# A change to a kernel

A Trainium2 kernel in raw Bass. Each change is traced through the code before it is run; then its result is given, and at the end why.

## The inputs

From the reference program:

~~~python
D_MODEL = 1024
BATCH = 1
SEQ = 1024
DEPTH = 1
DEC_BATCH = 1
DEC_SEQ = 64
PAST_LEN = 512
CHUNK = 64
HEAD_DIM = 64
A_HEADS = 8
A_KV = 2
IDX_HEADS = 4
IDX_DIM = 64
TOPK_MAX = 256
Q_BLOCK = 128
B_HEADS = 8
B_KV = 2
WINDOW = 128
W_CHUNKS = WINDOW // CHUNK
A_WIDTH = A_HEADS * HEAD_DIM
B_WIDTH = B_HEADS * HEAD_DIM
N_BUCKETS = 32
MAX_DISTANCE = 1024
EPS = 1e-6
NEG = -1e30
COL_NAMES = ('a_q', 'a_k', 'a_v', 'a_z', 'i_q', 'i_k', 'i_w', 'b_q', 'b_k', 'b_v', 'b_z', 'g_a', 'g_b')
COL_SIZES = (A_WIDTH, A_KV * HEAD_DIM, A_KV * HEAD_DIM, A_WIDTH, IDX_HEADS * IDX_DIM, IDX_DIM, IDX_HEADS,
             B_WIDTH, B_KV * HEAD_DIM, B_KV * HEAD_DIM, B_WIDTH, D_MODEL, D_MODEL)
IN_WIDTH = sum(COL_SIZES)
kernel_name = 'hybrid_dsa_swa_stream_step'
_drawn_inputs = setup_inputs
def setup_inputs(seed: int = 0) -> dict:
    key = jax.random.key(seed)
    ks = jax.random.split(key, 22)
    f32 = jnp.float32
    def nrm(k, shape, s=1.0):
        return s * jax.random.normal(k, shape, f32)
    wc = min(WINDOW, PAST_LEN)
    return {
        'x_prompt': nrm(ks[0], (BATCH, SEQ, D_MODEL)),
        'x_sample': nrm(ks[1], (DEC_BATCH, DEC_SEQ, D_MODEL)),
        'cache_a_k': nrm(ks[2], (DEPTH, DEC_BATCH, PAST_LEN, A_KV, HEAD_DIM)),
        'cache_a_v': nrm(ks[3], (DEPTH, DEC_BATCH, PAST_LEN, A_KV, HEAD_DIM)),
        'cache_a_ik': nrm(ks[4], (DEPTH, DEC_BATCH, PAST_LEN, IDX_DIM)),
        'cache_b_k': nrm(ks[5], (DEPTH, DEC_BATCH, wc, B_KV, HEAD_DIM)),
        'cache_b_v': nrm(ks[6], (DEPTH, DEC_BATCH, wc, B_KV, HEAD_DIM)),
        'c_prompt': nrm(ks[7], (BATCH, D_MODEL)),
        'c_sample': nrm(ks[8], (DEC_BATCH, D_MODEL)),
        'norm_g': 1.0 + nrm(ks[9], (DEPTH, D_MODEL), 0.05),
        'w_ada': nrm(ks[10], (DEPTH, D_MODEL, 3 * D_MODEL), 0.5 * D_MODEL ** -0.5),
        'b_ada': nrm(ks[11], (DEPTH, 3 * D_MODEL), 0.01),
        'w_in': nrm(ks[12], (DEPTH, D_MODEL, IN_WIDTH), D_MODEL ** -0.5),
        'a_q_norm': 1.0 + nrm(ks[13], (DEPTH, HEAD_DIM), 0.05),
        'a_k_norm': 1.0 + nrm(ks[14], (DEPTH, HEAD_DIM), 0.05),
        'b_q_norm': 1.0 + nrm(ks[15], (DEPTH, HEAD_DIM), 0.05),
        'b_k_norm': 1.0 + nrm(ks[16], (DEPTH, HEAD_DIM), 0.05),
        'b_sinks': nrm(ks[17], (DEPTH, B_HEADS)),
        'rel_bias': nrm(ks[18], (N_BUCKETS, A_HEADS + B_HEADS), 0.5),
        'w_oa': nrm(ks[19], (DEPTH, A_WIDTH, D_MODEL), A_WIDTH ** -0.5),
        'w_ob': nrm(ks[20], (DEPTH, B_WIDTH, D_MODEL), B_WIDTH ** -0.5),
        'w_out': nrm(ks[21], (DEPTH, D_MODEL, D_MODEL), D_MODEL ** -0.5),
    }
def setup_inputs(seed=0):
    import zlib
    import numpy as np
    out = dict(_drawn_inputs(seed))
    spreads = {}
    factors = {'cache_a_k': 5.068,
     'cache_a_v': 3.998,
     'cache_a_ik': 4.492,
     'b_ada': 4.099,
     'a_q_norm': 8.0,
     'b_q_norm': 43.38,
     'b_sinks': 64.0,
     'rel_bias': 6.302}
    for name, (base, spread) in spreads.items():
        noise = np.random.default_rng([zlib.crc32(name.encode()), seed]).standard_normal(out[name].shape)
        drawn = base * np.exp(spread * noise) if base else spread * noise
        out[name] = jnp.asarray(drawn.astype(out[name].dtype))
    for name, factor in factors.items():
        out[name] = (out[name] * factor).astype(out[name].dtype)
    return out
~~~

## The kernel

This version passes the check below. Parts that the changes do not touch are left out, as marked.

~~~python
import concourse.bass as bass
from concourse import mybir
from contextlib import ExitStack
F32 = mybir.dt.float32
F32R = mybir.dt.float32r
BF16 = mybir.dt.bfloat16
I32 = mybir.dt.int32
ALU = mybir.AluOpType
ACT = mybir.ActivationFunctionType
AX = mybir.AxisListType
D = 1024
KD = D // 128
SEQ, DEC, PAST, WIN = 1024, 64, 512, 128
TOK = SEQ + DEC
NT = SEQ // 128 + 1
SAMPLE = NT - 1
HD = 64
CHUNK = 64
IDX_W = 4 * HD + HD + 4
NAT_W = 1536
CW = 512
GROUPS = [(0, 384), (384, 384), (768, 320)]
NEG_BIG = 1e30
TAKEN = -3.0e38
KSEL, KSEL_S = 256, (PAST + DEC) // 4
BIAS_L = 1151
EPS = 1e-6
SBUF0 = 16512
def rows_of(t):
    return DEC if t == SAMPLE else 128
def keys_of(t):
    return PAST + DEC if t == SAMPLE else 128 * (t + 1)
def keys_b(t):
    return WIN + DEC if t == SAMPLE else (128 if t == 0 else 256)
def build_program(nc, t):
    ctx = ExitStack()
    with ctx:
        def at(name, shape, dt, offset):
            return nc.alloc_sbuf_tensor_at(name, shape, dt, offset=SBUF0 + offset)
        def sem(name):
            return ctx.enter_context(nc.semaphore(name))
        PS = ctx.enter_context(nc.psum_tensor("PS", [128, 8, 512], F32))
        def bank(b):
            return PS[:, b, :]
        HH = at("HH", [128, KD, TOK], F32R, 0)
        HL = at("HL", [128, KD, TOK], F32R, 34816)
        WB = 69632
        WH = [at(f"WH{i}", [128, KD, CW], F32R, WB + 32768 * i) for i in range(2)]
        WL = [at(f"WL{i}", [128, KD, CW], F32R, WB + 32768 * i + 16384) for i in range(2)]
        RAW = at("RAW", [128, 4, CW], F32, WB + 65536)
        XB = WB + 65536 + 8192
        XT = at("XT", [128, KD, TOK], F32, XB)
        IQT = at("IQT", [128, 4, TOK], F32R, XB)
        IKT = at("IKT", [128, 2, SEQ], F32R, XB + 17408)
        IKTS = at("IKTS", [128, 2, PAST + DEC], F32R, XB + 25600)
        STG2 = at("STG2", [128, 2, CW], F32, XB + 30208)
        STG = at("STG", [128, 3, CW], F32, XB)
        ZS = at("ZS", [128, 2, 384], F32, XB + 6144)
        ZC = at("ZC", [128, 2, 384], F32, XB + 9216)
        MASK = at("MASK", [128, 5184], BF16, XB + 24448)
        SCB = XB + 34816
        SC = at("SC", [128, 4800], F32, SCB)
        SM = SCB + 19200
        XNAT = [at(f"XN{i}", [128, D], F32, WB + 4096 * i) for i in range(8)] + \
               [at("XN8", [128, D], F32, 61440)]
        WADA = [at(f"WADA{k}", [128, 3 * D], F32, 12288 * k) for k in range(5)] + \
               [at(f"WADA{k}", [128, 3 * D], F32, WB + 32768 + 12288 * (k - 5)) for k in (5, 6)] + \
               [at("WADA7", [128, 3 * D], F32, SCB)]
        ONEH = at("ONEH", [32, BIAS_L], F32, WB + 32768 + 24576)
        BV = at("BV", [16, BIAS_L], F32, SCB + 12288)
        SQJ = at("SQJ", [128, D], F32, 65536)
        MROW = at("MROW", [2, 2 * D], F32, 61440)
        MROWG = at("MROWG", [2, D], F32, WB + 32768 + 24576)
        off = [SM]
        def small(name, shape, dt=F32):
            n = 1
            for s in shape[1:]:
                n *= s
            n *= 2 if dt == BF16 else 4
            h = at(name, shape, dt, off[0])
            off[0] += (n + 31) // 32 * 32
            return h
        IDF = small("IDF", [128, 128])
        IDR = small("IDR", [128, 128], F32R)
        IDB = small("IDB", [128, 128], BF16)
        GAM = small("GAM", [128, 4, HD])
        SINK = small("SINK", [128, 8])
        NSINK = small("NSINK", [128, 8])
        CS = small("CS", [128, KD, 2])
        CG = small("CG", [128, KD, 2])
        CSIL = small("CSIL", [128, KD, 2])
        NG = small("NG", [128, KD])
        BADA = small("BADA", [128, 24])
        RELB = small("RELB", [32, 16])
        MOD = small("MOD", [128, 24, 2])
        SCL = small("SCL", [128, KD, 2])
        SS = small("SS", [128, NT])
        RV = small("RV", [128, NT])
        RI = small("RI", [128, NT], I32)
        RT = small("RT", [128, NT])
        RY = small("RY", [128, NT])
        IW = small("IW", [128, NT, 4])
        GROW = small("GROW", [16, 128])
        M8 = small("M8", [128, 2, 8])
        NM = small("NM", [128, 2, 8])
        DEN = small("DEN", [128, 2, 8])
        ES = small("ES", [128, 2, 8])
        SD = small("SD", [128, 8])
        RDEN = small("RDEN", [128, 8])
        IN2 = [at(f"IN{i}", [128, 6, 2, HD], F32R, off[0] + 3072 * i) for i in range(2)]
        NIDX = at("NIDX", [128, 2, IDX_W], F32, off[0] + 6144)
        CIK = at("CIK", [128, 4, HD], F32, off[0] + 6144 + 2624)
        SSQ = at("SSQ", [128, NT * 20], F32, off[0] + 9792)
        RVQ = at("RVQ", [128, NT * 20], F32, off[0])
        RIQ = at("RIQ", [128, NT * 20], I32, off[0] + 768)
        RTQ = at("RTQ", [128, NT * 20], F32, off[0] + 1536)
        RYQ = at("RYQ", [128, NT * 20], F32, XB + 23552)
        assert SBUF0 + off[0] + 9792 + 720 <= 229344, off[0]
        BTA = at("BTA", [128, 8, 1024], F32, 0)
        BTB = at("BTB", [128, 8, 256], F32, 32768)
        KTA = at("KTA", [128, 2, 2, SEQ], F32R, 40960)
        KTAS = at("KTAS", [128, 2, 2, PAST + DEC], F32R, 57344)
        QKV = at("QKV", [128, 2, NAT_W], F32, WB)
        QS = at("QS", [128, 16, 2, HD], F32R, WB + 12288)
        KS = at("KS", [128, 4, 4, HD], F32R, WB + 20480)
        QT = [at("QT0", [128, 16, 128], F32R, WB + 24576), at("QT1", [128, 16, 128], F32R, WB + 65536)]
        BT0 = at("BT0", [128, 8, 128], F32, WB + 65536)
        VA0 = at("VA0", [128, 128], F32, SCB + 18432)
        KTB = at("KTB", [128, 2, 2, SEQ], F32R, 102400)
        KTBS = at("KTBS", [128, 2, 2, WIN + DEC], F32R, 118784)
        VA = at("VA", [128, 8, 128], F32, 121856)
        VAS = at("VAS", [128, 5, 128], F32, 125952)
        VB = at("VB", [128, 8, 128], F32, 128512)
        VBS = at("VBS", [128, 2, 128], F32, 132608)
        XNB = at("XNB", [128, 20, HD], F32, XB + 6144)
        XG = at("XG", [128, 20, HD], F32, XB + 12288)
        LG = [at("LG0", [128, 1024], F32, XB), at("LG1", [128, 1024], F32, XB + 17408)]
        ATTN = [at("ATTN0", [128, 512], F32, XB + 4096), at("ATTN1", [128, 512], F32, 67584)]
        PB = [at("PB0", [128, 1024], F32, SCB), at("PB1", [128, 1024], F32, SCB + 4096), at("PB2", [128, 1024], F32, off[0] + 4096)]
        ZT = at("ZT", [128, 4, 128], F32, XB + 21504)
        PT = at("PT", [128, 2, 1024], F32, SCB + 8192)
        KSC = at("KSC", [128, 2, 4, HD], F32R, SCB + 16384)
        ATS = at("ATS", [128, 2, 4, 128], F32, off[0])
        CK = at("CK", [128, 5, 128], F32, off[0] + 8192)
        ZH = at("ZH", [128, KD, TOK], F32R, 0)
        ZL = at("ZL", [128, KD, TOK], F32R, 34816)
        MH = at("MH", [128, KD, TOK], F32R, 69632)
        ML = at("ML", [128, KD, TOK], F32R, 104448)
        ZST = [at(f"ZST{g}", [128, KD, GROUPS[g][1]], F32, (WB, WB + 12288, 122880)[g]) for g in range(3)]
        WOH = [at("WOH0", [128, KD, 128], F32R, 135168), at("WOH1", [128, KD, 128], F32R, XB)]
        WOL = [at("WOL0", [128, KD, 128], F32R, 139264), at("WOL1", [128, KD, 128], F32R, XB + 4096)]
        ORAW = at("ORAW", [128, 2, KD, 128], F32, XB + 8192)
        GT = at("GT", [128, 3, 2, 384], F32, XB + 16384)
        TM = at("TM", [128, 2, 3, 384], F32, XB + 25600)
        GATE = at("GATE", [128, 2, D], F32, SCB)
        YW = 256
        NYC = D // YW
        UH = [at("UH0", [128, KD, YW], F32R, SCB + 8192)] + \
             [at(f"UH{i}", [128, KD, YW], F32R, 16384 * (i - 1)) for i in range(1, NYC)]
        UL = [at("UL0", [128, KD, YW], F32R, off[0])] + \
             [at(f"UL{i}", [128, KD, YW], F32R, 16384 * (i - 1) + 8192) for i in range(1, NYC)]
        UQ = [at("UQ0", [128, 2, YW], F32, SCB + 16384), at("UQ1", [128, 2, YW], F32, off[0] + 8192)]
        URAW = [at(f"URAW{i}", [128, KD, YW], F32, XB + 8192 * i) for i in range(2)]
        XR = at("XR", [128, 3, YW], F32, 57344)
        YT = at("YT", [128, 3, YW], F32, 57344 + 3072)
        YO = at("YO", [128, 3, YW], F32, 57344 + 6144)
        snat = nc.dram_tensor("snat", [TOK, NAT_W], F32).ap()
        gz = nc.dram_tensor("gz", [3 * D, TOK], F32).ap()
        attd = nc.dram_tensor("attd", [D, TOK], F32).ap()
        btad = nc.dram_tensor("btad", [128, 8, 1024], F32).ap()
        btbd = nc.dram_tensor("btbd", [128, 8, 256], F32).ap()
        bvd = nc.dram_tensor("bvd", [16, BIAS_L], F32).ap()
        gated = nc.dram_tensor("gated", [2 * KD, 128], F32).ap()
# ... lines 174 to 196 left out
        gated_out = sem("gated_out")
# ... lines 198 to 249 left out
        uq_in = [sem(f"uq_in{i}") for i in range(2)]
# ... lines 251 to 254 left out
        ow_lo = sem("ow_lo")
# ... lines 256 to 259 left out
        m_lo = sem("m_lo")
        gate_in = sem("gate_in")
        uraw_in = [sem(f"uraw_in{i}") for i in range(2)]
        u_hi = sem("u_hi")
        u_lo = sem("u_lo")
# ... lines 265 to 268 left out
        y_out = [sem(f"y_out{i}") for i in range(3)]
        SOFF = {}
        o = 0
        for tt in range(2, NT):
            SOFF[tt] = o
            o += keys_of(tt)
        MOFF = {}
        o = 0
        for tt in range(NT):
            MOFF[tt] = o
            o += keys_of(tt)
        PARTS = [(0, 256), (256, 640), (640, TOK)]
        def tcols(tt):
            return slice(128 * tt, 128 * tt + rows_of(tt))
        CHUNKS = [("idx", 0, IDX_W)]
# ... lines 284 to 286 left out
        NCH = len(CHUNKS)
        PIECES = []
# ... lines 289 to 293 left out
        NP = len(PIECES)
        PEND = [len([1 for c, _, _ in PIECES if c <= e]) for e in range(NCH)]
        ZP = [p for p, (c, j, w) in enumerate(PIECES) if w[0] == "z"]
        NAT0 = 4
        STG_Q = [p - NT for p in range(NP)]
        NST = [len([q for q in STG_Q if q >= 0 and q % 3 == i]) for i in range(3)]
        W_FIRST = 4
        def ibank(i):
            return (0, 1, 4, 5)[i] if i < NAT0 else 0
        def pbank(p):
            return (1, 1, 1, 1, 1, 0, 1, 0, 1)[p] if p < NT else (p - 7) % 4
        ITEMS = NT + PAST // 128
        EARLY_ROUNDS = 8
        SCORED = [tt for tt in range(2, NT)]
        SHEADS = [(tt, h) for tt in SCORED for h in range(4)]
        UNITS = [(tt, br, h) for tt in range(NT) for br in range(2) for h in range(8)]
        NU = len(UNITS)
        OPROJ = [(0, 0), (0, 1), (1, 0), (1, 1), (0, 2), (1, 2)] + [(j, g) for j in range(2, KD) for g in range(3)]
        def unit_keys(u):
            tt, br, _ = UNITS[u]
            return keys_b(tt) if br else keys_of(tt)
        S0, S1 = -23, NU + 9
        TP = {s: [] for s in range(S0, S1)}
# ... lines 317 to 320 left out
        for tt in range(NT):
# ... lines 322 to 330 left out
        TQ = [(s, x) for s in range(S0, S1) for x in TP[s]]
        TIDX = {x: q for q, (_, x) in enumerate(TQ)}
        EARLY_T = 4
        assert all(TQ[n][1] == ("Q", 0, n) for n in range(EARLY_T))
        PREP0 = {16 * (tt - 1): tt for tt in range(NT)}
        CACHE_STEP = {16 * (2 + i): i for i in range(5)}
        LOAD_AT, NORM_AT, SPLIT_AT = -7, -5, 2
        def prep(s, after):
            return PREP0.get(s - after)
        def k_stores(tt):
            return tt + 1 + (tt >= SAMPLE - 1) + (tt >= SAMPLE)
        EV = []
# ... lines 343 to 349 left out
        def evacs(q):
            return EV[:q + 1].count("V"), EV[:q + 1].count("S")
        def wait_evacs(eng, q):
            v, a = evacs(q)
            if v:
                eng.wait_ge(tev_dve, v)
            if a:
                eng.wait_ge(tev_act, a)
        def wait_evac(eng, q):
            eng.wait_ge(tev_dve if EV[q] == "V" else tev_act, evacs(q)[EV[q] == "S"])
        def last_t(u):
            return TIDX[("P", u, (unit_keys(u) + 511) // 512 - 1)]
# ... lines 362 to 399 left out
        def rsqrt_chain(link, out, ss, v, i, tmp, scale):
            link(nc.vector.tensor_scalar(v, ss, scale, EPS, ALU.mult, ALU.add))
            link(nc.vector.tensor_scalar(i, v.bitcast(I32), 1, None, ALU.arith_shift_right))
            link(nc.vector.tensor_scalar(i, i, -1.0, float(0x5F3759DF), ALU.mult, ALU.add))
            for step in range(3):
                y = out if step else i.bitcast(F32)
                link(nc.vector.tensor_tensor(tmp, y, y, ALU.mult))
                link(nc.vector.tensor_tensor(tmp, tmp, v, ALU.mult))
                link(nc.vector.tensor_scalar(tmp, tmp, -0.5, 1.5, ALU.mult, ALU.add))
                link(nc.vector.tensor_tensor(out, y, tmp, ALU.mult))
        w_all_v = t["w_all"].rearrange("(k p) n -> p k n", p=128)
        N_SMALL = 7
        block = ctx.enter_context(nc.Block())
        @block.sync
        def _(sp):
            def raw_load(n):
                c, k = n // KD, n % KD
                if c >= NCH:
                    return
                if n >= 4:
                    sp.wait_ge(lo_done, n - 3)
                _, c0, cw = CHUNKS[c]
                sp.dma_start(RAW[:, n % 4, 0:cw], w_all_v[:, k, c0:c0 + cw]).then_inc(raw_in[n % 4], 16)
            def wada_load(k):
                sp.dma_start(WADA[k][:], t["w_ada"][128 * k:128 * (k + 1), :]).then_inc(wada_in[k], 16)
            def xn_load(tt):
                src = t["x_sample"] if tt == SAMPLE else t["x_prompt"][tcols(tt), :]
                sp.dma_start(XNAT[tt][0:rows_of(tt), :], src).then_inc(x_in[tt], 16)
# ... lines 428 to 521 left out
            def o_load(j):
                if j >= KD:
                    return
                if j >= 2:
                    sp.wait_ge(ow_lo, j - 1)
                sp.dma_start(ORAW[:, j % 2, :, :], wo_v[:, :, 128 * j:128 * (j + 1)]).then_inc(oraw_in[j % 2], 16)
            def z_load(g):
                for i in range(2):
                    sp.wait_ge(att_out[i], 16 * min(3 * (g + 1), NT))
                g0, gn = GROUPS[g]
                sp.dma_start(ZST[g][:], att_v[:, :, g0:g0 + gn]).then_inc(z_in[g], 16)
            def g_load(i):
                j, g = OPROJ[i]
                g0, gn = GROUPS[g]
                for b in range(2):
                    sp.dma_start(GT[:, i % 3, b, 0:gn], gz[D * (1 + b) + 128 * j:D * (1 + b) + 128 * (j + 1), g0:g0 + gn]).then_inc(g_in[i % 3], 16)
            def early_loads():
                sp.wait_ge(qs_lo, NT)
                sp.wait_ge(tr_pe, TIDX[("K", SAMPLE, 1)] + 1)
                sp.wait_ge(k_out, 16 * k_stores(SAMPLE))
                sp.wait_ge(xn4_ready, NT)
                z_load(0)
                z_load(1)
                for j in range(2):
                    o_load(j)
            for s in range(S0, S1):
# ... lines 548 to 555 left out
                if tt is not None and tt >= 2:
                    sp.wait_ge(xg_ready, tt - 1)
                    sp.dma_start(QKV[0:rows_of(tt), tt % 2, :], snat[tcols(tt), :]).then_inc(qkv_in[tt % 2], 16)
                if s % 8 == 0 and 8 <= s < NU + 8:
                    g = s // 8 - 1
                    if g >= 1:
                        wait_evac(sp, TIDX[("A", (g - 1) // 2, (g - 1) % 2)])
                    sp.dma_start(ZT[:, :, 0:rows_of(g // 2)],
                                 gz[512 * (g % 2):512 * (g % 2) + 512, tcols(g // 2)].rearrange("(b p) n -> p b n", p=128)).then_inc(zt_in, 16)
                tt = prep(s, SPLIT_AT)
                if tt is not None:
# ... lines 567 to 583 left out
            for i in range(3 * KD):
# ... lines 585 to 589 left out
                if i == 6:
                    sp.wait_ge(gated_out, 16)
                    for b in range(2):
                        sp.dma_start(GATE[:, b, :], bass.AP(gated.tensor, 128 * b, [[0, 128], [256, KD], [1, 128]])).then_inc(gate_in, 16)
                if g == 2:
                    o_load(j + 2)
                if g == 1 and 2 <= j < 6:
                    q = j - 2
                    if q >= 2:
                        sp.wait_ge(u_lo, 2 * (q - 1))
                    sp.dma_start(UQ[q % 2][:], wout_v[:, 2 * q:2 * q + 2, 0:YW]).then_inc(uq_in[q % 2], 16)
            sp.wait_ge(o_pe, 3 * KD)
            def u_load(c):
                if c >= 3:
                    sp.wait_ge(u_lo, KD * (c - 1))
                sp.dma_start(URAW[c % 2][:], wout_v[:, :, YW * c:YW * (c + 1)]).then_inc(uraw_in[c % 2], 16)
            def x_load(i):
                if i >= NYC * NT:
                    return
                c, tt = i // NT, i % NT
                if i >= 3:
                    sp.wait_ge(y_add, i - 2)
                src = t["x_sample"] if tt == SAMPLE else t["x_prompt"][tcols(tt), :]
                sp.dma_start(XR[0:rows_of(tt), i % 3, :], src[:, YW * c:YW * (c + 1)]).then_inc(xr_in[i % 3], 16)
            for i in range(3):
                x_load(i)
            u_load(1)
            u_load(2)
            for i in range(NYC * NT):
                c, tt = i // NT, i % NT
                if i == NT + 4:
                    u_load(3)
                x_load(i + 3)
                sp.wait_ge(y_add, i + 1)
                dst = t["y_sample"] if tt == SAMPLE else t["y_prompt"][tcols(tt), :]
                sp.dma_start(dst[:, YW * c:YW * (c + 1)], YO[0:rows_of(tt), i % 3, :]).then_inc(y_out[i % 3], 16)
            for i in range(3):
                sp.wait_ge(y_out[i], 16 * NYC * NT // 3)
# ... lines 628 to 631 left out
        def u_low(pool, c):
            for k in range(KD):
                pool.wait_ge(u_hi, KD * c + k + 1)
                nc.gpsimd.tensor_tensor(UL[c][:, k, :], URAW[c % 2][:, k, :], UH[c][:, k, :].bitcast(F32), ALU.subtract).then_inc(u_lo, 1)
        @block.gpsimd
        def _(pool):
            def w_lo(n):
                c, k = n // KD, n % KD
                if c >= NCH:
                    return
                cw = CHUNKS[c][2]
                pool.wait_ge(hi_done, n + 1)
                nc.gpsimd.tensor_tensor(WL[c % 2][:, k, 0:cw], RAW[:, n % 4, 0:cw],
                                        WH[c % 2][:, k, 0:cw].bitcast(F32), ALU.subtract).then_inc(lo_done, 1)
            for n in range(KD):
                w_lo(n)
            pool.wait_ge(mod_pe, 1)
            for n in range(KD, KD + W_FIRST):
                w_lo(n)
            for i in range(ITEMS):
                slot = IN2[i % 2]
                r = rows_of(i) if i < NT else 128
                pool.wait_ge(idx_hi, i + 1)
                if i < NT:
                    nc.gpsimd.tensor_tensor(slot[0:r, 0:4, 1, :], NIDX[0:r, i % 2, 0:256].rearrange("p (h d) -> p h d", h=4),
# ... lines 657 to 668 left out
            for p, (c, j, w) in enumerate(PIECES):
                if c == 1:
                    continue
                if w[0] == "z":
                    z = ZP.index(p)
                    q = STG_Q[p]
                    gn = GROUPS[w[2]][1]
                    pool.wait_ge(piece_ev, p + 1)
                    pool.wait_ge(stg_out[q % 3], 16 * (q // 3))
                    nc.gpsimd.tensor_tensor(STG[:, q % 3, 0:gn], ZS[:, z % 2, 0:gn], ZC[:, z % 2, 0:gn], ALU.mult).then_inc(z_pool, 1)
                if j < KD:
                    w_lo(KD * (c + 1) + j)
            pool.wait_ge(z_pool, len(ZP))
            pool.wait_ge(rms_ready, 1)
            for s in range(S0, S1):
                tt = prep(s, NORM_AT)
                if tt is not None:
                    r = rows_of(tt)
                    q = QKV[0:r, tt % 2, :]
                    pool.wait_ge(qkv_in[tt % 2], 16 * (tt // 2 + 1))
                    for g, (c0, h0, n) in enumerate(((0, 0, 8), (512, 8, 2), (768, 10, 8), (1280, 18, 2))):
                        last = nc.gpsimd.tensor_tensor(
                            XG[0:r, h0:h0 + n, :], q[:, c0:c0 + 64 * n].rearrange("p (h d) -> p h d", h=n),
                            GAM[0:r, g:g + 1, :].broadcast_to([r, n, HD]), ALU.mult)
                    last.then_inc(xg_ready, 1)
                    pool.wait_ge(xg_ready, tt + 1)
                    if tt >= 1:
                        pool.wait_ge(k_out, 16 * k_stores(tt - 1))
                        pool.wait_ge(qs_lo, tt)
                    nc.gpsimd.tensor_tensor(XNB[0:r, :, :], XG[0:r, :, :],
                                            RYQ[0:r, 20 * tt:20 * tt + 20].unsqueeze(2).broadcast_to([r, 20, HD]), ALU.mult).then_inc(xn4_ready, 1)
                tt = prep(s, SPLIT_AT)
                if tt is not None:
                    r = rows_of(tt)
                    pool.wait_ge(qs_hi, tt + 1)
                    for br in range(2):
                        nc.gpsimd.tensor_tensor(QS[0:r, 8 * br:8 * br + 8, 1, :], XNB[0:r, 10 * br:10 * br + 8, :],
# ... lines 706 to 711 left out
                if s in CACHE_STEP:
                    i = CACHE_STEP[s]
                    pool.wait_ge(cache_hi, i + 1)
                    for b in range(2):
                        last = nc.gpsimd.tensor_tensor(KSC[:, :, 2 + b, :], CK[:, i, :].rearrange("p (h d) -> p h d", h=2),
                                                       KSC[:, :, 0, :].bitcast(F32), ALU.subtract)
                    last.then_inc(cache_lo, 1)
            for j in range(2):
                pool.wait_ge(ow_hi, j + 1)
                nc.gpsimd.tensor_tensor(WOL[j % 2][:], ORAW[:, j % 2, :, :], WOH[j % 2][:].bitcast(F32), ALU.subtract).then_inc(ow_lo, 1)
            for i in range(3 * KD):
                j, g = OPROJ[i]
                g0, gn = GROUPS[g]
                pool.wait_ge(m_hi, i + 1)
                nc.gpsimd.tensor_tensor(ML[:, j, g0:g0 + gn], TM[:, i % 2, 2, 0:gn], MH[:, j, g0:g0 + gn].bitcast(F32), ALU.subtract).then_inc(m_lo, 1)
                if g == 2 and j + 2 < KD:
                    pool.wait_ge(ow_hi, j + 3)
                    nc.gpsimd.tensor_tensor(WOL[j % 2][:], ORAW[:, j % 2, :, :], WOH[j % 2][:].bitcast(F32), ALU.subtract).then_inc(ow_lo, 1)
                if g == 1 and 2 <= j < 6:
                    q = j - 2
                    pool.wait_ge(u_hi, 2 * (q + 1))
                    nc.gpsimd.tensor_tensor(UL[0][:, 2 * q:2 * q + 2, :], UQ[q % 2][:], UH[0][:, 2 * q:2 * q + 2, :].bitcast(F32), ALU.subtract).then_inc(u_lo, 2)
            u_low(pool, 1)
            for i in range(NYC * NT):
                c, tt = i // NT, i % NT
                if tt == 4 and c + 2 < NYC:
                    u_low(pool, c + 2)
                r = rows_of(tt)
                pool.wait_ge(y_mul, i + 1)
                pool.wait_ge(xr_in[i % 3], 16 * (i // 3 + 1))
                if i >= 3:
                    pool.wait_ge(y_out[i % 3], 16 * (i // 3))
                nc.gpsimd.tensor_tensor(YO[0:r, i % 3, :], YT[0:r, i % 3, :], XR[0:r, i % 3, :], ALU.add).then_inc(y_add, 1)
        @block.scalar
        def _(act):
            def w_hi(n):
                c, k = n // KD, n % KD
                if c >= NCH:
                    return
                cw = CHUNKS[c][2]
                act.wait_ge(raw_in[n % 4], 16 * (n // 4 + 1))
                if k == 0 and c == 2:
                    act.wait_ge(idx_pe, NT)
                if k == 0 and c >= 3:
                    act.wait_ge(piece_pe, PEND[c - 2])
                nc.scalar.activation(WH[c % 2][:, k, 0:cw], RAW[:, n % 4, 0:cw], ACT.Copy).then_inc(hi_done, 1)
            act.wait_ge(c_in, 16)
            nc.scalar.activation(CG[:], CS[:], ACT.Sigmoid).then_inc(c_sig, 1)
            for q in range(2 * NT):
# ... lines 761 to 763 left out
                nc.scalar.activation(XT[:, 4 * half:4 * half + 4, tcols(tt)],
                                     bank(q % 2).rearrange("p (k n) -> p k n", k=4)[:, :, 0:r], ACT.Copy).then_inc(xt_evac, 1)
            for n in range(KD):
                w_hi(n)
            act.wait_ge(ada_done, 1)
            nc.scalar.copy(MROW[:, D:2 * D], PS[0:2, 4:6, :].rearrange("p b n -> p (b n)")).then_inc(mrow_act, 1)
            def idx_out(i):
                r = rows_of(i)
                act.wait_ge(idx_pe, i + 1)
                if i >= 2:
                    act.wait_ge(ik_out[i % 2], 16 * (i // 2))
                    act.wait_ge(idx_lo, i - 1)
                nc.scalar.activation(NIDX[0:r, i % 2, :], bank(ibank(i))[0:r, 0:IDX_W], ACT.Copy).then_inc(idx_evac, 1)
            for part, (a, b) in enumerate(PARTS):
                if part == 2:
                    idx_out(0)
                for k in range(KD):
                    act.wait_ge(h_ready, KD * part + k + 1)
                    nc.scalar.activation(HH[:, k, a:b], XT[:, k, a:b], ACT.Copy).then_inc(hh_done, 1)
                    if part == 1:
                        w_hi(KD + k)
            def relus(tt):
                for h in range(4):
                    n = SHEADS.index((tt, h))
                    r, nk = rows_of(tt), keys_of(tt)
                    act.wait_ge(score_pe, n + 1)
                    v = PS[0:r, 4 + 2 * (n % 2):6 + 2 * (n % 2), :].rearrange("p b n -> p (b n)")[:, 0:nk]
                    nc.scalar.activation(v, v, ACT.Relu, scale=HD ** -0.5 * 0.5).then_inc(relu_done, 1)
            def nat_evac(c, j, p):
                r = rows_of(j)
                dst = STG2[0:r, p % 2, :] if c == 1 else STG[0:r, STG_Q[p] % 3, :]
                if c == 1 and p >= 2:
                    act.wait_ge(stg2_out[p % 2], 16 * (p // 2))
                nc.scalar.activation(dst, bank(pbank(p))[0:r, :], ACT.Copy).then_inc(nat_copied, 1)
                act.wait_ge(nat_copied, p + 1)
                blocks = [b for b in range(8) if (8 * (c - 1) + b) % 12 < 10]
# ... lines 800 to 805 left out
            for i in range(ITEMS + 1):
# ... lines 807 to 811 left out
                if NT <= i < ITEMS:
                    act.wait_ge(idx_t, i - 1)
                    act.wait_ge(cik_in, 16)
                    nc.scalar.activation(IN2[i % 2][:, 4, 0, :], CIK[:, i - NT, :], ACT.Copy)
                    nc.scalar.activation(IN2[i % 2][:, 4, 1, :], CIK[:, i - NT, :], ACT.Copy).then_inc(idx_hi, 1)
                if NT <= i < ITEMS:
                    for n in range(2):
# ... lines 819 to 837 left out
            def high_parts(tt):
                r = rows_of(tt)
                act.wait_ge(xn4_ready, tt + 1)
                if tt >= 1:
                    act.wait_ge(tr_pe, TIDX[("K", tt - 1, 1)] + 1)
                    act.wait_ge(qs_lo, tt)
                for b in range(2):
                    nc.scalar.activation(QS[0:r, 8 * b:8 * b + 8, 0, :], XNB[0:r, 10 * b:10 * b + 8, :], ACT.Copy)
                    for d in range(2):
                        last = nc.scalar.activation(KS[0:r, 2 * b:2 * b + 2, d, :], XNB[0:r, 10 * b + 8:10 * b + 10, :], ACT.Copy)
                last.then_inc(qs_hi, 1)
            def bias_table(j):
                if j < 4:
                    cols, dst, first = slice(256 * j, 256 * j + 256), btad, 127 + 256 * j
                else:
                    cols, dst, first = slice(0, 256), btbd, 8 * BIAS_L + 895
                act.wait_ge(bvd_out, 16)
                nc.scalar.dma_start(dst[:, :, cols].rearrange("p h j -> h p j"),
                                    bass.AP(bvd.tensor, first, [[BIAS_L, 8], [-1, 128], [1, 256]])).then_inc(bias_out, 16)
# ... lines 857 to 883 left out
            def attention_high(g, half):
                g0, gn = GROUPS[g]
                act.wait_ge(z_in[g], 16)
                ks = slice(4 * half, 4 * half + 4)
                nc.scalar.activation(ZH[:, ks, g0:g0 + gn], ZST[g][:, ks, :], ACT.Copy).then_inc(az_hi, 1)
            for s in range(S0, S1):
                if s == 0:
# ... lines 891 to 906 left out
                if s == NU - 3:
                    act.wait_ge(oraw_in[0], 16)
                    act.wait_ge(qk_pe, NU - 16)
                    nc.scalar.activation(WOH[0][:], ORAW[:, 0, :, :], ACT.Copy).then_inc(ow_hi, 1)
                if s in (NU - 1, NU + 1):
                    act.wait_ge(min_done, NU - 8)
# ... lines 913 to 931 left out
            act.wait_ge(oraw_in[1], 16)
            nc.scalar.activation(WOH[1][:], ORAW[:, 1, :, :], ACT.Copy).then_inc(ow_hi, 1)
            for i in range(3 * KD):
                j, g = OPROJ[i]
                g0, gn = GROUPS[g]
                act.wait_ge(m_dve, i + 1)
                nc.scalar.activation(MH[:, j, g0:g0 + gn], TM[:, i % 2, 2, 0:gn], ACT.Copy).then_inc(m_hi, 1)
                if i == 1:
                    for half in range(2):
                        attention_high(2, half)
                if g == 2 and j + 2 < KD:
                    act.wait_ge(oraw_in[j % 2], 16 * (j // 2 + 2))
                    act.wait_ge(o_pe, i + 1)
                    nc.scalar.activation(WOH[j % 2][:], ORAW[:, j % 2, :, :], ACT.Copy).then_inc(ow_hi, 1)
                if g == 1 and 2 <= j < 6:
                    q = j - 2
                    act.wait_ge(uq_in[q % 2], 16 * (q // 2 + 1))
                    nc.scalar.activation(UH[0][:, 2 * q:2 * q + 2, :], UQ[q % 2][:], ACT.Copy).then_inc(u_hi, 2)
            for c in range(1, NYC):
                act.wait_ge(uraw_in[c % 2], 16 * ((c + 1) // 2))
                for k in range(KD):
                    nc.scalar.activation(UH[c][:, k, :], URAW[c % 2][:, k, :], ACT.Copy).then_inc(u_hi, 1)
        @block.vector
        def _(dve):
            V = nc.vector
            steps = [0]
            def link(ins):
                steps[0] += 1
                ins.then_inc(dve_step, 1)
                dve.wait_ge(dve_step, steps[0])
# ... lines 962 to 995 left out
            def h_low(part, k):
                a, b = PARTS[part]
                dve.wait_ge(hh_done, KD * part + k + 1)
                V.tensor_tensor(HL[:, k, a:b], XT[:, k, a:b], HH[:, k, a:b].bitcast(F32), ALU.subtract).then_inc(hl_done, 1)
            def idx_high(i):
                r = rows_of(i)
                slot = IN2[i % 2]
                if i >= 2:
                    dve.wait_ge(idx_t, i - 1)
                dve.wait_ge(idx_evac, i + 1)
                V.tensor_copy(slot[0:r, 0:4, 0, :], NIDX[0:r, i % 2, 0:256].rearrange("p (h d) -> p h d", h=4))
                V.tensor_copy(IW[0:r, i, :], NIDX[0:r, i % 2, 320:324])
                V.tensor_copy(slot[0:r, 4, :, :], NIDX[0:r, i % 2, 256:320].unsqueeze(1).broadcast_to([r, 2, HD])).then_inc(idx_hi, 1)
# ... lines 1009 to 1057 left out
            def mask(tt):
                r, nk = rows_of(tt), keys_of(tt)
                V.tensor_scalar(MASK[0:r, MOFF[tt]:MOFF[tt] + nk], SC[0:r, SOFF[tt]:SOFF[tt] + nk],
                                -2.0e38, NEG_BIG, ALU.is_gt, ALU.mult).then_inc(mask_done, 1)
# ... lines 1062 to 1084 left out
            def attention_low(q):
                g, ks = q // 2, slice(4 * (q % 2), 4 * (q % 2) + 4)
                g0, gn = GROUPS[g]
                dve.wait_ge(az_hi, q + 1)
                V.tensor_tensor(ZL[:, ks, g0:g0 + gn], ZST[g][:, ks, :], ZH[:, ks, g0:g0 + gn].bitcast(F32), ALU.subtract).then_inc(az_lo, 1)
# ... lines 1090 to 1151 left out
            for i in range(3 * KD):
# ... lines 1153 to 1156 left out
                if i >= 2:
                    dve.wait_ge(m_lo, i - 1)
                V.tensor_tensor(TM[:, i % 2, 0, 0:gn], bank(2 * (i % 2))[:, 0:gn], GT[:, i % 3, 0, 0:gn], ALU.mult)
                link(V.tensor_tensor(TM[:, i % 2, 1, 0:gn], bank(2 * (i % 2) + 1)[:, 0:gn], GT[:, i % 3, 1, 0:gn], ALU.mult))
                V.tensor_tensor(TM[:, i % 2, 2, 0:gn], TM[:, i % 2, 0, 0:gn], TM[:, i % 2, 1, 0:gn], ALU.add).then_inc(m_dve, 1)
                if i == 1:
                    for q in range(4, 6):
                        attention_low(q)
            dve.wait_ge(gate_in, 32)
            for i in range(NYC * NT):
                c, tt = i // NT, i % NT
# ... lines 1168 to 1171 left out
                V.tensor_tensor(YT[0:r, i % 3, :], bank(4 + i % 3)[0:r, 0:YW],
                                GATE[0:r, int(tt == SAMPLE), YW * c:YW * (c + 1)], ALU.mult).then_inc(y_mul, 1)
        @block.tensor
        def _(pe):
            T = nc.tensor
            def three(out, wh, wl, mh, ml, first, last):
                T.matmul(out, wh, mh, start=first, stop=False)
                T.matmul(out, wh, ml, start=False, stop=False)
                return T.matmul(out, wl, mh, start=False, stop=last)
            def ada(k):
                pe.wait_ge(wada_in[k], 16)
                for c in range(6):
                    last = T.matmul(bank(2 + c)[0:2, :], CSIL[:, k, :], WADA[k][:, 512 * c:512 * (c + 1)],
                                    start=(k == 0), stop=(k == KD - 1))
                return last
            def bias_rows(i):
                n = min(512, BIAS_L - 512 * i)
                if i == 2:
                    pe.wait_ge(bias_sb, 1)
                T.matmul(bank(i % 2)[0:16, 0:n], RELB[:], ONEH[:, 512 * i:512 * i + n], start=True, stop=True).then_inc(bias_pe, 1)
            def x_transposes(tt):
                r = rows_of(tt)
                pe.wait_ge(xn_ready, tt + 1)
                for half in range(2):
                    q = 2 * tt + half
                    if q >= 2:
                        pe.wait_ge(xt_evac, q - 1)
                    for b in range(4):
                        k = 4 * half + b
                        last = T.transpose(bank(q % 2)[:, 128 * b:128 * b + r], XNAT[tt][0:r, 128 * k:128 * (k + 1)], IDF[0:r, 0:r])
                    last.then_inc(xt_pe, 1)
# ... lines 1203 to 1232 left out
            def score_head(tt, h):
                r, nk = rows_of(tt), keys_of(tt)
                keys = IKTS if tt == SAMPLE else IKT
                n = SHEADS.index((tt, h))
                if n >= 2:
                    pe.wait_ge(acc_done, n - 1)
                for b in range(0, nk, 512):
                    m = min(512, nk - b)
                    out = PS[0:r, 4 + 2 * (n % 2) + b // 512, 0:m]
                    for part in range(2):
                        last = T.matmul(out, IQT[:, h, tcols(tt)], keys[:, part, b:b + m], start=(part == 0), stop=(part == 1))
                last.then_inc(score_pe, 1)
            def piece(p, quarters=range(4)):
# ... lines 1246 to 1257 left out
                H, L = WH[c % 2], WL[c % 2]
# ... lines 1259 to 1269 left out
            def score(tt, p):
                for h in range(4):
                    if h == 0:
                        if p is not None:
                            piece(p, [0])
                        pe.wait_ge(idx_tev, ITEMS if tt == SAMPLE else tt + 1)
                    score_head(tt, h)
                    if p is not None and h >= 1:
                        piece(p, [h])
            def project(i):
                r = rows_of(i)
                part = [q for q in range(3) if PARTS[q][1] >= 128 * i + r][0]
                pe.wait_ge(hl_done, KD * (part + 1))
                if i >= NAT0:
                    pe.wait_ge(idx_evac, 1 if i == NAT0 else i)
                for k in range(KD):
                    last = three(bank(ibank(i))[0:r, 0:IDX_W], HH[:, k, tcols(i)], HL[:, k, tcols(i)],
                                 WH[0][:, k, 0:IDX_W], WL[0][:, k, 0:IDX_W], k == 0, k == KD - 1)
                last.then_inc(idx_pe, 1)
# ... lines 1289 to 1412 left out
            for i in range(3 * KD):
                j, g = OPROJ[i]
                g0, gn = GROUPS[g]
                if g == 0:
                    pe.wait_ge(ow_lo, j + 1)
                if j == 0:
                    pe.wait_ge(az_lo, 2 * (g + 1))
# ... lines 1420 to 1426 left out
            for i in range(NYC * NT):
                c, tt = i // NT, i % NT
                if c == 0 and tt % 3 == 0:
                    pe.wait_ge(m_lo, 3 * (KD - 1) + tt // 3 + 1)
                if tt == 0:
                    pe.wait_ge(u_lo, KD * (c + 1))
                if i >= 3:
                    pe.wait_ge(y_mul, i - 2)
                for k in range(KD):
                    last = three(bank(4 + i % 3)[0:rows_of(tt), 0:YW], MH[:, k, tcols(tt)], ML[:, k, tcols(tt)],
                                 UH[c][:, k, :], UL[c][:, k, :], k == 0, k == KD - 1)
                last.then_inc(y_pe, 1)
    return nc
_OUTS = [((1, SEQ, D)), ((1, DEC, D)),
         (1, 1, SEQ, 2, HD), (1, 1, SEQ, 2, HD), (1, 1, SEQ, HD), (1, 1, WIN, 2, HD), (1, 1, WIN, 2, HD),
         (1, 1, DEC, 2, HD), (1, 1, DEC, 2, HD), (1, 1, DEC, HD), (1, 1, WIN, 2, HD), (1, 1, WIN, 2, HD)]
_OUT_NAMES = ["y_prompt", "y_sample", "pa_k", "pa_v", "pa_ik", "pb_k", "pb_v", "sa_k", "sa_v", "sa_ik", "sb_k", "sb_v"]
_OUT_SHAPES = [(SEQ, D), (DEC, D), (SEQ, 128), (SEQ, 128), (SEQ, HD), (WIN, 128), (WIN, 128),
               (DEC, 128), (DEC, 128), (DEC, HD), (WIN, 128), (WIN, 128)]
def kernel(**inputs):
# ... lines 1447 to 1453 left out
    def cols(v):
        return np.ascontiguousarray(v.reshape(-1, 128).T)
# ... lines 1456 to 1476 left out
    for name, a in arrays.items():
        a = np.ascontiguousarray(a)
        ins[f"in_{name}"] = a
        t[name] = nc.dram_tensor(f"in_{name}", a.shape, mybir.dt.from_np(a.dtype), kind="ExternalInput").ap()
    for name, shape in zip(_OUT_NAMES, _OUT_SHAPES):
        t[name] = nc.dram_tensor(f"out_{name}", shape, F32, kind="ExternalOutput").ap()
# ... lines 1483 to 1486 left out
~~~

## The check

Each version is built for the chip and then run in the instruction-level simulator with its race detector on. The run must end, and the outputs must be finite and agree with the reference within bounds. A version can fail by a data race, a semaphore race, a deadlock, NaN or inf, wrong values, a read of memory that it has not written, or a refusal by the build. The simulator fills memory that was never written with NaN and refuses most reads of bytes that still belong to an earlier tile. The race detector takes semaphore waits and drains, with what follows from them, as order. Queue order serves between TensorE's matmuls and transposes, except in the row-tile case below; on another engine it does not order a compute instruction's write after an earlier compute instruction's read, whatever the distance. It also counts as data races, when nothing orders them, two engines on one PSUM bank and 32-partition quadrant, reads included; two matmuls from different row tiles of one tiling mode into one bank and quadrant; and two Pool instructions in which different Q7 cores both read or both write the same 16 partitions, the cores being counted from each operand's start partition. A wait on an engine's compute instruction covers its earlier compute instructions. Most reads of SBUF or PSUM bytes last written under another tensor's name are refused, padding included.

## Change 1, to the kernel above

~~~diff
--- before.py
+++ after.py
@@ -152,18 +152,18 @@
         ORAW = at("ORAW", [128, 2, KD, 128], F32, XB + 8192)
         GT = at("GT", [128, 3, 2, 384], F32, XB + 16384)
         TM = at("TM", [128, 2, 3, 384], F32, XB + 25600)
-        GATE = at("GATE", [128, 2, D], F32, SCB)
-        YW = 256
+        YW = 512
         NYC = D // YW
-        UH = [at("UH0", [128, KD, YW], F32R, SCB + 8192)] + \
-             [at(f"UH{i}", [128, KD, YW], F32R, 16384 * (i - 1)) for i in range(1, NYC)]
-        UL = [at("UL0", [128, KD, YW], F32R, off[0])] + \
-             [at(f"UL{i}", [128, KD, YW], F32R, 16384 * (i - 1) + 8192) for i in range(1, NYC)]
-        UQ = [at("UQ0", [128, 2, YW], F32, SCB + 16384), at("UQ1", [128, 2, YW], F32, off[0] + 8192)]
-        URAW = [at(f"URAW{i}", [128, KD, YW], F32, XB + 8192 * i) for i in range(2)]
-        XR = at("XR", [128, 3, YW], F32, 57344)
-        YT = at("YT", [128, 3, YW], F32, 57344 + 3072)
-        YO = at("YO", [128, 3, YW], F32, 57344 + 6144)
+        GATE = at("GATE", [128, 2, D], F32, 0)
+        UH = [at("UH0", [128, KD, YW], F32R, SCB), at("UH1", [128, KD, YW], F32R, 8192)]
+        UL0 = [at("UL0", [128, 4, YW], F32R, off[0]), at("UL4", [128, 4, YW], F32R, XB + 8192)]
+        UL1 = at("UL1", [128, KD, YW], F32R, 24576)
+        UL = [[UL0[k // 4][:, k % 4, :] for k in range(KD)], [UL1[:, k, :] for k in range(KD)]]
+        UQ = [at("UQ0", [128, YW], F32, SCB + 16384), at("UQ1", [128, YW], F32, off[0] + 8192)]
+        URAW = at("URAW", [128, KD, YW], F32, XB + 16384)
+        XR = at("XR", [128, 3, YW], F32, 40960)
+        YT = at("YT", [128, 3, YW], F32, 40960 + 6144)
+        YO = at("YO", [128, 3, YW], F32, 40960 + 12288)
         snat = nc.dram_tensor("snat", [TOK, NAT_W], F32).ap()
         gz = nc.dram_tensor("gz", [3 * D, TOK], F32).ap()
         attd = nc.dram_tensor("attd", [D, TOK], F32).ap()
@@ -259,7 +259,7 @@
         m_hi = sem("m_hi")
         m_lo = sem("m_lo")
         gate_in = sem("gate_in")
-        uraw_in = [sem(f"uraw_in{i}") for i in range(2)]
+        uraw_in = sem("uraw_in")
         u_hi = sem("u_hi")
         u_lo = sem("u_lo")
         xr_in = [sem(f"xr_in{i}") for i in range(3)]
@@ -309,6 +309,8 @@
         UNITS = [(tt, br, h) for tt in range(NT) for br in range(2) for h in range(8)]
         NU = len(UNITS)
         OPROJ = [(0, 0), (0, 1), (1, 0), (1, 1), (0, 2), (1, 2)] + [(j, g) for j in range(2, KD) for g in range(3)]
+        UQ_AT = {8 + 2 * q: q for q in range(KD)}
+        YS = NYC * NT
         def unit_keys(u):
             tt, br, _ = UNITS[u]
             return keys_b(tt) if br else keys_of(tt)
@@ -587,52 +589,42 @@
                     sp.wait_ge(m_dve, i - 2)
                 if i >= 1:
                     g_load(i)
-                if i == 6:
-                    sp.wait_ge(gated_out, 16)
-                    for b in range(2):
-                        sp.dma_start(GATE[:, b, :], bass.AP(gated.tensor, 128 * b, [[0, 128], [256, KD], [1, 128]])).then_inc(gate_in, 16)
                 if g == 2:
                     o_load(j + 2)
-                if g == 1 and 2 <= j < 6:
-                    q = j - 2
+                if i in UQ_AT:
+                    q = UQ_AT[i]
                     if q >= 2:
-                        sp.wait_ge(u_lo, 2 * (q - 1))
-                    sp.dma_start(UQ[q % 2][:], wout_v[:, 2 * q:2 * q + 2, 0:YW]).then_inc(uq_in[q % 2], 16)
+                        sp.wait_ge(u_lo, q - 1)
+                    sp.dma_start(UQ[q % 2][:], wout_v[:, q, 0:YW]).then_inc(uq_in[q % 2], 16)
             sp.wait_ge(o_pe, 3 * KD)
-            def u_load(c):
-                if c >= 3:
-                    sp.wait_ge(u_lo, KD * (c - 1))
-                sp.dma_start(URAW[c % 2][:], wout_v[:, :, YW * c:YW * (c + 1)]).then_inc(uraw_in[c % 2], 16)
             def x_load(i):
-                if i >= NYC * NT:
+                if i >= YS:
                     return
                 c, tt = i // NT, i % NT
                 if i >= 3:
                     sp.wait_ge(y_add, i - 2)
                 src = t["x_sample"] if tt == SAMPLE else t["x_prompt"][tcols(tt), :]
                 sp.dma_start(XR[0:rows_of(tt), i % 3, :], src[:, YW * c:YW * (c + 1)]).then_inc(xr_in[i % 3], 16)
+            sp.wait_ge(gated_out, 16)
+            for b in range(2):
+                sp.dma_start(GATE[:, b, :], bass.AP(gated.tensor, 128 * b, [[0, 128], [256, KD], [1, 128]])).then_inc(gate_in, 16)
             for i in range(3):
                 x_load(i)
-            u_load(1)
-            u_load(2)
-            for i in range(NYC * NT):
+            sp.wait_ge(m_lo, 3 * KD)
+            for k in range(0, KD, 4):
+                sp.dma_start(URAW[:, k:k + 4, :], wout_v[:, k:k + 4, YW:2 * YW]).then_inc(uraw_in, 16)
+            for i in range(YS):
                 c, tt = i // NT, i % NT
-                if i == NT + 4:
-                    u_load(3)
                 x_load(i + 3)
                 sp.wait_ge(y_add, i + 1)
                 dst = t["y_sample"] if tt == SAMPLE else t["y_prompt"][tcols(tt), :]
                 sp.dma_start(dst[:, YW * c:YW * (c + 1)], YO[0:rows_of(tt), i % 3, :]).then_inc(y_out[i % 3], 16)
             for i in range(3):
-                sp.wait_ge(y_out[i], 16 * NYC * NT // 3)
+                sp.wait_ge(y_out[i], 16 * YS // 3)
             sp.wait_ge(ik_out[0], 16 * 5)
             sp.wait_ge(ik_out[1], 16 * 4)
             sp.wait_ge(copy_out, 16 * 6)
             sp.wait_ge(k_out, 16 * k_stores(SAMPLE))
-        def u_low(pool, c):
-            for k in range(KD):
-                pool.wait_ge(u_hi, KD * c + k + 1)
-                nc.gpsimd.tensor_tensor(UL[c][:, k, :], URAW[c % 2][:, k, :], UH[c][:, k, :].bitcast(F32), ALU.subtract).then_inc(u_lo, 1)
         @block.gpsimd
         def _(pool):
             def w_lo(n):
@@ -727,21 +719,24 @@
                 if g == 2 and j + 2 < KD:
                     pool.wait_ge(ow_hi, j + 3)
                     nc.gpsimd.tensor_tensor(WOL[j % 2][:], ORAW[:, j % 2, :, :], WOH[j % 2][:].bitcast(F32), ALU.subtract).then_inc(ow_lo, 1)
-                if g == 1 and 2 <= j < 6:
-                    q = j - 2
-                    pool.wait_ge(u_hi, 2 * (q + 1))
-                    nc.gpsimd.tensor_tensor(UL[0][:, 2 * q:2 * q + 2, :], UQ[q % 2][:], UH[0][:, 2 * q:2 * q + 2, :].bitcast(F32), ALU.subtract).then_inc(u_lo, 2)
-            u_low(pool, 1)
-            for i in range(NYC * NT):
+                if i in UQ_AT:
+                    q = UQ_AT[i]
+                    pool.wait_ge(u_hi, q + 1)
+                    if q == 4:
+                        pool.wait_ge(ow_lo, KD)
+                    nc.gpsimd.tensor_tensor(UL[0][q], UQ[q % 2][:], UH[0][:, q, :].bitcast(F32), ALU.subtract).then_inc(u_lo, 1)
+            for i in range(YS):
                 c, tt = i // NT, i % NT
-                if tt == 4 and c + 2 < NYC:
-                    u_low(pool, c + 2)
                 r = rows_of(tt)
                 pool.wait_ge(y_mul, i + 1)
                 pool.wait_ge(xr_in[i % 3], 16 * (i // 3 + 1))
                 if i >= 3:
                     pool.wait_ge(y_out[i % 3], 16 * (i // 3))
                 nc.gpsimd.tensor_tensor(YO[0:r, i % 3, :], YT[0:r, i % 3, :], XR[0:r, i % 3, :], ALU.add).then_inc(y_add, 1)
+                if i < KD // 2:
+                    for k in range(2 * i, 2 * i + 2):
+                        pool.wait_ge(u_hi, KD + k + 1)
+                        nc.gpsimd.tensor_tensor(UL[1][k], URAW[:, k, :], UH[1][:, k, :].bitcast(F32), ALU.subtract).then_inc(u_lo, 1)
         @block.scalar
         def _(act):
             def w_hi(n):
@@ -943,14 +938,13 @@
                     act.wait_ge(oraw_in[j % 2], 16 * (j // 2 + 2))
                     act.wait_ge(o_pe, i + 1)
                     nc.scalar.activation(WOH[j % 2][:], ORAW[:, j % 2, :, :], ACT.Copy).then_inc(ow_hi, 1)
-                if g == 1 and 2 <= j < 6:
-                    q = j - 2
+                if i in UQ_AT:
+                    q = UQ_AT[i]
                     act.wait_ge(uq_in[q % 2], 16 * (q // 2 + 1))
-                    nc.scalar.activation(UH[0][:, 2 * q:2 * q + 2, :], UQ[q % 2][:], ACT.Copy).then_inc(u_hi, 2)
-            for c in range(1, NYC):
-                act.wait_ge(uraw_in[c % 2], 16 * ((c + 1) // 2))
-                for k in range(KD):
-                    nc.scalar.activation(UH[c][:, k, :], URAW[c % 2][:, k, :], ACT.Copy).then_inc(u_hi, 1)
+                    nc.scalar.activation(UH[0][:, q, :], UQ[q % 2][:], ACT.Copy).then_inc(u_hi, 1)
+            for k in range(KD):
+                act.wait_ge(uraw_in, 16 * (k // 4 + 1))
+                nc.scalar.activation(UH[1][:, k, :], URAW[:, k, :], ACT.Copy).then_inc(u_hi, 1)
         @block.vector
         def _(dve):
             V = nc.vector
@@ -1169,7 +1163,7 @@
                 dve.wait_ge(y_pe, i + 1)
                 if i >= 3:
                     dve.wait_ge(y_add, i - 2)
-                V.tensor_tensor(YT[0:r, i % 3, :], bank(4 + i % 3)[0:r, 0:YW],
+                V.tensor_tensor(YT[0:r, i % 3, :], bank(4 + i % 3)[0:r, :],
                                 GATE[0:r, int(tt == SAMPLE), YW * c:YW * (c + 1)], ALU.mult).then_inc(y_mul, 1)
         @block.tensor
         def _(pe):
@@ -1433,8 +1427,8 @@
                 if i >= 3:
                     pe.wait_ge(y_mul, i - 2)
                 for k in range(KD):
-                    last = three(bank(4 + i % 3)[0:rows_of(tt), 0:YW], MH[:, k, tcols(tt)], ML[:, k, tcols(tt)],
-                                 UH[c][:, k, :], UL[c][:, k, :], k == 0, k == KD - 1)
+                    last = three(bank(4 + i % 3)[0:rows_of(tt), :], MH[:, k, tcols(tt)], ML[:, k, tcols(tt)],
+                                 UH[c][:, k, :], UL[c][k], k == 0, k == KD - 1)
                 last.then_inc(y_pe, 1)
     return nc
 _OUTS = [((1, SEQ, D)), ((1, DEC, D)),
~~~

### Trace

1. Hunks in order.
   - Layout: `YW` 256→512, `NYC` 4→2. `GATE` moves to 0, `UH0` to SCB, `UH1` to 8192. `UL0`/`UL4` go to off[0] and XB+8192, `UL1` to 24576. `UQ` becomes one 512-wide row each. `URAW` is single at XB+16384. `XR`/`YT`/`YO` start at 40960.
   - Semaphores: `uraw_in` becomes one instead of two.
   - Constants: `UQ_AT = {8 + 2 * q: q for q in range(KD)}` and `YS`.
   - Sync: the GATE load moves after `o_pe` 24. The UQ loads follow `UQ_AT`. URAW loads as two DMAs after `m_lo` 24. `u_load` is gone.
   - Pool: UL0 row q is made at `UQ_AT`, with a new `ow_lo` wait at q == 4. UL1 is made in the first four y steps.
   - Scalar: UH0 goes row by row; UH1 is eight rows behind `uraw_in`.
   - Vector and Tensor: full 512-wide banks, `UL[c][k]`.

2. Byte ranges relative to SBUF0. WB=69632, XB=143360, SCB=178176, SM=197376. The small tensors sum to 4320, so off[0]=201696.
   - UH0 is 178176..194560 and UQ0 is 194560..196608, below SM.
   - UL0 is 201696..209888 and UQ1 is 209888..211936. Adding 16512 gives 228448, under 229344.
   - UL4 is 151552..159744, exactly ORAW.
   - URAW is 159744..176128, over GT (159744..168960) and part of TM (168960..178176).
   - GATE is 0..8192, UH1 8192..24576, UL1 24576..40960, XR from 40960, and YO ends at 59392. All of these lie in ZH/ZL and below MH at 69632. No new names collide among themselves.

3. Does UH0 overwrite live probabilities? Rows 0..3 cover PB0 and PB1, rows 4..7 cover PT. ACT writes row 0 at i=8, after `act.wait_ge(m_dve, i + 1)`, so m_dve ≥ 9. The vector product behind that reads banks written by output-projection matmuls, which Tensor issues after its attention work. The old UH0 already sat on PT, and the PB readers are covered by the same chain. `m_dve` 9 closes it.

4. UQ double buffer. Q=0 loads at i=8, q=1 at i=10, q=2 at i=12 behind `u_lo` 1. That count means row 0 was subtracted, and Pool had waited `u_hi` 1, so ACT's read of UQ0 was finished too. At q=7 the wait is `u_lo` 6, meaning rows 0..5 are done, which includes row 5 in UQ1. The wait values are right. `uq_in[q % 2]` at 16*(q//2+1) has only one load in flight per semaphore.

5. UL4 lies on ORAW, so row 4 must follow the last read of the ORAW bytes that it lies on. The new lines are `if q == 4: pool.wait_ge(ow_lo, KD)`, with KD = 8. Can this count be reached when Pool gets there? `ow_lo` has two printed increment sites, both on Pool.
   - The loop `for j in range(2)` gives 2.
   - `if g == 2 and j + 2 < KD:` gives one for each j = 0..5, which is 6. The full total is 8.

6. Where those six fall. `OPROJ` starts (0,0),(0,1),(1,0),(1,1),(0,2),(1,2), so j=0,g=2 is i=4 and j=1,g=2 is i=5. After that, i = 6 + 3*(j-2) + g.
   - j=2,g=2 is i=8.
   - j=3,g=2 is i=11.
   - j=4,g=2 is i=14.
   - j=5,g=2 is i=17.

   `ow_lo` after each: 3, 4, 5, 6, 7, 8.

7. Where q == 4 falls: 8 + 2*4 = 16. There OPROJ[16] is (5,1). Pool arrives at i=16 having issued 2 + 5 = 7 increments. The eighth is issued by Pool's own iteration i=17, behind this wait in the same stream.

8. Could another engine supply the eighth? The remaining users of `ow_lo` are waits: Sync's `sp.wait_ge(ow_lo, j - 1)` and Tensor's `pe.wait_ge(ow_lo, j + 1)`. These mean one increment per j, made by the subtraction that writes WOL. The left-out Pool stretches lie in the projection and attention loops, and an extra increment there would release Tensor's j waits before WOL was written. So the count is 7 and Pool's wait for 8 never passes.

9. What the others do. Pool stops at i=16 with `m_lo` at 17 and `u_lo` at 4. Vector at i=19 waits `m_lo` 18 and stops. Tensor at j=7,g=0 (i=21) needs `ow_lo` 8. Sync's q=6 load at i=20 waits `u_lo` 5. Nothing leads back to release Pool.

10. Could something fail earlier than i=16? UL0 rows 0..3 over ATS and PB2 are written after `u_hi`, which follows `m_dve`, so the chain of step 3 orders them. Row 4 itself is never written. UQ1 over CK keeps its old place and its old size of 2048 bytes. The full-bank matmuls come only after the output projection.

11. Later places, briefly.
   - GATE, XR and UH1 over ZH/ZL: the GATE and XR loads follow `sp.wait_ge(o_pe, 3 * KD)`, and UH1 follows `uraw_in`, whose loads follow `m_lo` 24. Ordered.
   - URAW over GT and TM: `m_lo` 24 covers the readers through `m_hi` and `m_dve`.
   - A 512-wide fp32 output fills exactly one PSUM bank, which is legal. Banks 4..6 rotate behind `y_mul`.
   - `uraw_in`: two DMAs are both in flight on one semaphore while ACT waits for 16. The Trainium skill's DMA page warns that per-engine increments of a second DMA can fill such a count before the first has landed. This is a real semaphore race, but the code that meets it is reached only after `m_lo` 24, which never comes.

12. Weighing. The self-wait at i=16 holds on every schedule: seven increments exist, eight are demanded, and the eighth is behind the wait. The `uraw_in` race lies beyond it and is never reached. The forecast is a hang, with Pool at the `ow_lo` wait.

Verdict before the run: it deadlocks (chance of passing: 2 in 100).

### Result

The version deadlocked.

~~~text
DeadlockException: Deadlock detected!
simulate(): machine quiescent with 32 timeline(s) still parked — deadlock:
  core 0 I-11679: parked on SemWait { wait: SyncWait { sync_type: semaphore, id: 209, ant_name: Some("ow_lo"), wait_mode: sem_ge_imm, wait_value: Some(8), wait_reg: None }, receive_overhead_ns: 12 }
  core 0 I-1419: parked on SemWait { wait: SyncWait { sync_type: semaphore, id: 209, ant_name: Some("ow_lo"), wait_mode: sem_ge_imm, wait_value: Some(8), wait_reg: None }, receive_overhead_ns: 35 }
  core 0 I-3469: parked on SemWait { wait: SyncWait { sync_type: semaphore, id: 214, ant_name: Some("m_dve"), wait_mode: sem_ge_imm, wait_value: Some(20), wait_reg: None }, receive_overhead_ns: 8 }
[cut]
~~~

## Trying a fix

Step 7 found it: of the two waits printed for `ow_lo` 8, one is Pool's at i=16, the other likely Tensor's for j=7; `m_dve` 20 is Scalar's at i=19. Rows 4 and 5 need only count 7; rows 6 and 7 need 8. Step 11's `uraw_in` race is mended too.

~~~diff
--- before.py
+++ after.py
@@ -260,5 +260,5 @@
         m_lo = sem("m_lo")
         gate_in = sem("gate_in")
-        uraw_in = sem("uraw_in")
+        uraw_in = [sem(f"uraw_in{i}") for i in range(2)]
         u_hi = sem("u_hi")
         u_lo = sem("u_lo")
@@ -613,5 +613,5 @@
             sp.wait_ge(m_lo, 3 * KD)
             for k in range(0, KD, 4):
-                sp.dma_start(URAW[:, k:k + 4, :], wout_v[:, k:k + 4, YW:2 * YW]).then_inc(uraw_in, 16)
+                sp.dma_start(URAW[:, k:k + 4, :], wout_v[:, k:k + 4, YW:2 * YW]).then_inc(uraw_in[k // 4], 16)
             for i in range(YS):
                 c, tt = i // NT, i % NT
@@ -723,6 +723,6 @@
                     q = UQ_AT[i]
                     pool.wait_ge(u_hi, q + 1)
-                    if q == 4:
-                        pool.wait_ge(ow_lo, KD)
+                    if q >= 4:
+                        pool.wait_ge(ow_lo, KD - 1 + q // 6)
                     nc.gpsimd.tensor_tensor(UL[0][q], UQ[q % 2][:], UH[0][:, q, :].bitcast(F32), ALU.subtract).then_inc(u_lo, 1)
             for i in range(YS):
@@ -944,5 +944,5 @@
                     nc.scalar.activation(UH[0][:, q, :], UQ[q % 2][:], ACT.Copy).then_inc(u_hi, 1)
             for k in range(KD):
-                act.wait_ge(uraw_in, 16 * (k // 4 + 1))
+                act.wait_ge(uraw_in[k // 4], 16)
                 nc.scalar.activation(UH[1][:, k, :], URAW[:, k, :], ACT.Copy).then_inc(u_hi, 1)
         @block.vector
~~~

Rows 4 and 5 lie on `ORAW` slot 0, last read by the seventh subtraction at i=14; rows 6 and 7 lie on slot 1, last read by the eighth at i=17, before row 6 at i=20. Both waits can pass. Each half of `URAW` gets its own semaphore, so no other load can fill its count; that costs one semaphore more. The remaining risk is an overlap with a left-out access, which the first run never reached. Chance of passing: 90 in 100.

The patched version passed the check.

The run confirms that waits for 7 at i=16 and 8 at i=20 can pass and that the order they leave satisfies the check; the patched version was not run on a chip. The deadlock is cured with the whole schedule kept. The waits at rows 5 and 7 repeat counts that Pool has already waited for, so they add no order. The split of `uraw_in` is right by its rule, but no run tested it alone. The messages name no engine: Pool's wait follows from the printed lines, while Tensor's, marked as likely, rests partly on left-out ones.

## Why change 1 failed

The deciding rule comes from the code: a stream cannot pass a wait whose missing increment it issues itself further on. A chip would hang as well, because the semaphore could not reach the count there either; that is not run. Before the change the low parts of `UH0` all lay from off[0] on, away from `ORAW`, so Pool needed no wait on its own count.

The trace in hindsight. The forecast was right, and steps 5 to 8 decided it. Step 3's claim about the PB readers and step 10's use of it rest partly on left-out attention lines; the pass of the patched version bears them out. Step 8 argues about left-out Pool stretches; the first result settles it. Step 11 named a second fault, two loads in flight on one `uraw_in`: increments of the second load are ordered neither after the wait for 16 nor after the increments that it counts. No run reached that race; in the patched version each load has its own semaphore.

To carry over. When a wait for a count is added to a stream that also increments the semaphore, list by iteration the increments that the stream issues before the wait, add those that other streams can issue without passing it, and check that they reach the count, above all where a new schedule table decides the iteration.
